# A change to a kernel

A Trainium2 kernel in raw Bass for eight cores. Each change is traced through the code before it is run; then its result is given, and at the end why.

## The inputs

From the reference program:

~~~python
D_MODEL = 1024
BATCH = 8
SEQ = 2048
DEPTH = 1
MIX_WIDTH = D_MODEL
CONV_WIDTH = D_MODEL // 2
ATTN_WIDTH = MIX_WIDTH - CONV_WIDTH
N_DIFF_HEADS = 4
DIFF_HEAD_DIM = ATTN_WIDTH // (2 * N_DIFF_HEADS)
DIFF_V_DIM = 2 * DIFF_HEAD_DIM
CONV_KERNEL = 31
CONV_PAD = (CONV_KERNEL - 1) // 2
ROPE_THETA = 10000.0
Q_BLOCK = 128
EPS = 1e-6
LN_EPS = 1e-5
IN_COLS = 3 * CONV_WIDTH + 4 * ATTN_WIDTH
def setup_inputs(seed: int = 0) -> dict:
    key = jax.random.key(seed)
    ks = jax.random.split(key, 18)
    f32 = jnp.float32
    nrm = lambda k, shape, sc: jax.random.normal(k, shape, f32) * sc
    return {
        "x": nrm(ks[0], (BATCH, SEQ, D_MODEL), 1.0),
        "norm_g": 1.0 + nrm(ks[1], (DEPTH, D_MODEL), 0.02),
        "w_in": nrm(ks[2], (DEPTH, D_MODEL, IN_COLS), D_MODEL ** -0.5),
        "conv_w": nrm(ks[3], (DEPTH, CONV_KERNEL, CONV_WIDTH), CONV_KERNEL ** -0.5),
        "conv_b": nrm(ks[4], (DEPTH, CONV_WIDTH), 0.02),
        "conv_ln_g": 1.0 + nrm(ks[5], (DEPTH, CONV_WIDTH), 0.02),
        "conv_ln_b": nrm(ks[6], (DEPTH, CONV_WIDTH), 0.02),
        "w_pw": nrm(ks[7], (DEPTH, CONV_WIDTH, CONV_WIDTH), CONV_WIDTH ** -0.5),
        "b_pw": nrm(ks[8], (DEPTH, CONV_WIDTH), 0.02),
        "lambda_q1": nrm(ks[9], (DEPTH, DIFF_HEAD_DIM), 0.1),
        "lambda_k1": nrm(ks[10], (DEPTH, DIFF_HEAD_DIM), 0.1),
        "lambda_q2": nrm(ks[11], (DEPTH, DIFF_HEAD_DIM), 0.1),
        "lambda_k2": nrm(ks[12], (DEPTH, DIFF_HEAD_DIM), 0.1),
        "head_norm_g": 1.0 + nrm(ks[13], (DEPTH, DIFF_V_DIM), 0.02),
        "w_out": nrm(ks[14], (DEPTH, MIX_WIDTH, D_MODEL), MIX_WIDTH ** -0.5),
        "final_norm_g": 1.0 + nrm(ks[15], (D_MODEL,), 0.02),
    }
~~~

## The kernel

This version passes the check below.

~~~python
import numpy as np
import ml_dtypes
import concourse.bass as bass
import concourse.mybir as mybir
from concourse.bass_utils import run_bass_kernel_spmd
F32 = mybir.dt.float32
BF16 = mybir.dt.bfloat16
ALU = mybir.AluOpType
AF = mybir.ActivationFunctionType
AX = mybir.AxisListType
S = 2048
D = 1024
C = 512
NT = S // 128
NCORES = 8
KW = 31
PADL = 16
UW = PADL + S + 16
EPS = 1e-6
LN_EPS = 1e-5
LAM_INIT = 0.2
VW = 130
NP = NT // 2
NG_ITERS = 32 * NP
def build():
    nc = bass.Bass("TRN2", target_bir_lowering=False)
    def din(name, shape, dt=F32):
        return nc.dram_tensor(name, shape, dt, kind="ExternalInput").ap()
    x = din("x", [S, D])
    norm_g = din("norm_g", [8, 128])
    w_in = din("w_in", [D, 3584])
    conv_w = din("conv_w", [KW * 4, 128])
    conv_b = din("conv_b", [4, 128])
    ln_g = din("ln_g", [4, 128])
    ln_b = din("ln_b", [4, 128])
    w_pw = din("w_pw", [C, C])
    b_pw = din("b_pw", [4, 128])
    lq1 = din("lq1", [1, 64])
    lk1 = din("lk1", [1, 64])
    lq2 = din("lq2", [1, 64])
    lk2 = din("lk2", [1, 64])
    head_g = din("head_g", [1, 128])
    w_out = din("w_out", [D, D])
    fin_g = din("fin_g", [1, D])
    c_identb = din("c_identb", [128, 128], BF16)
    c_identf = din("c_identf", [128, 128])
    c_rot = din("c_rot", [128, 128], BF16)
    c_ones = din("c_ones", [128, 128], BF16)
    c_cos = din("c_cos", [128, S])
    c_sin = din("c_sin", [128, S])
    out = nc.dram_tensor("out", [S, D], F32, kind="ExternalOutput").ap()
    off = [16512]
    def sb(name, shape, dt, at=None):
        nbytes = int(np.prod(shape[1:])) * (2 if dt == BF16 else 4)
        if at is None:
            at = off[0]
            off[0] += (nbytes + 63) // 64 * 64
        return nc.alloc_sbuf_tensor_at(name, shape, dt, offset=at), at
    identb, _ = sb("identb", [128, 128], BF16)
    identf, _ = sb("identf", [128, 128], F32)
    rotm, _ = sb("rotm", [128, 128], BF16)
    onesm, _ = sb("onesm", [128, 128], BF16)
    rows_c, _ = sb("rows_c", [8, 128], F32)
    colv, _ = sb("colv", [128, 160], F32)
    lam4, _ = sb("lam4", [128, 4, 64], F32)
    small, _ = sb("small", [128, 256], F32)
    cT0, _ = sb("cT0", [128, S], F32)
    cwh, _ = sb("cwh", [128, 4, 32], F32)
    wpw, _ = sb("wpw", [128, 4, C], BF16)
    hT, hT_at = sb("hT", [128, 8, S], BF16)
    xs, xs_at = sb("xs", [128, 4, D], F32)
    uT, uT_at = sb("uT", [128, 4, UW], BF16)
    sga, _ = sb("sga", [128, 4, S], BF16)
    Gt, G_at = sb("Gt", [128, NT, 512], BF16)
    QT, QT_at = sb("QT", [128, 4, S], BF16)
    KT, KT_at = sb("KT", [128, 4, S], BF16)
    Vg, V_at = sb("Vg", [128, NT, 4, VW], BF16)
    wsl, W_at = sb("wsl", [128, 3, 8, 512], BF16)
    rt1, _ = sb("rt1", [128, 2, 512], F32)
    rt2, _ = sb("rt2", [128, 2, 512], F32)
    junk, T_at = sb("junk", [128, D], BF16)
    xnb, _ = sb("xnb", [128, 2, D], BF16)
    thb, _ = sb("thb", [128, 2, 512], F32)
    qbb, _ = sb("qbb", [128, 2, 512], BF16)
    assert off[0] <= 229376, off[0]
    yT = hT
    yb, _ = sb("yb", [128, NT, 512], BF16, at=hT_at)
    cosT, _ = sb("cosT", [128, S], F32, at=xs_at)
    sinT, _ = sb("sinT", [128, S], F32, at=xs_at + 8192)
    Eb, _ = sb("Eb", [128, 3, 2, 512], BF16, at=xs_at)
    at_t, _ = sb("at_t", [128, 2, 4, 128], F32, at=xs_at + 6144)
    at_o, _ = sb("at_o", [128, 2, 4, 128], F32, at=xs_at + 6144 + 4096)
    cTl = [cT0, sb("cT1", [128, S], F32, at=T_at)[0], sb("cT2", [128, S], F32, at=W_at)[0],
           sb("cT3", [128, S], F32, at=W_at + 8192)[0]]
    rows_a, _ = sb("rows_a", [128, 128], F32, at=QT_at)
    rows_b, _ = sb("rows_b", [32, 128], F32, at=QT_at + 512)
    fgB, _ = sb("fgB", [128, D], F32, at=uT_at)
    cb, _ = sb("cb", [128, 4, S], BF16, at=hT_at + 16384)
    csql = [sb("csq%d" % i, [128, S], BF16, at=uT_at + i * UW * 2)[0] for i in range(4)]
    sT, _ = sb("sT", [128, 4, S], BF16, at=V_at)
    wout, _ = sb("wout", [128, 8, D], BF16, at=G_at)
    ln_r, _ = sb("ln_r", [128, 4, 512], F32, at=QT_at)
    ln_n, _ = sb("ln_n", [128, 4, 512], F32, at=QT_at + 8192)
    ln_v, _ = sb("ln_v", [128, 2, 512], F32, at=KT_at + 4096)
    ln_x, _ = sb("ln_x", [128, 4, 512], F32, at=KT_at + 8192)
    rbuf, _ = sb("rbuf", [128, 3, D], F32, at=W_at + 16384)
    junk5, _ = sb("junk5", [128, D], BF16, at=W_at + 28672)
    PA = nc.alloc_psum_tensor("PA", [128, 4, 512], F32)
    PB = nc.alloc_psum_tensor("PB", [128, 4, 512], F32)
    PBb = PB[:].bitcast(BF16)
    pe, act, dve, pool, sp = nc.tensor, nc.scalar, nc.vector, nc.gpsimd, nc.sync
    sem = nc.alloc_semaphore
    d_c0, d_const, d_cs, d_wpw, d_wout, d_fg = [sem("d_" + n) for n in ("c0", "const", "cs", "wpw", "wout", "fg")]
    d_x = [sem("d_x%d" % i) for i in range(4)]
    d_w = [sem("d_w%d" % i) for i in range(3)]
    d_o = [sem("d_out%d" % i) for i in range(3)]
    s_pro, s_xtp, s_pj, s_rot, s_sc, s_pv, s_st, s_ybt, s_pw, s_po = [
        sem("pe_" + n) for n in ("pro", "xtp", "proj", "rot", "score", "pv", "stat", "ybt", "pw", "po")]
    s_rms, s_lam, s_th, s_sga, s_qb, s_v, s_g, s_e, s_epi, s_la, s_sil, s_ybe, s_f = [
        sem("act_" + n) for n in ("rms", "lam", "tanh", "sga", "qb", "v", "gate", "exp", "epi", "lnstat", "silu",
                                  "ybe", "fin")]
    s_cst, s_xn, s_hT, s_u, s_t1, s_t2, s_dr, s_red, s_lv, s_npd, s_ya, s_res, s_out = [
        sem("dve_" + n) for n in ("const", "xn", "hT", "u", "t1", "t2", "drain", "red", "lnstat", "norm", "ya", "res",
                                  "out")]
    s_tap = [sem("dve_tap%d" % i) for i in range(4)]
    s_mem, s_add, s_cb, s_sq, s_tail, s_npp = [
        sem("pool_" + n) for n in ("memset", "rope", "cb", "sq", "tail", "norm")]
    SS1, RS1 = 0, 16
    LAMC = 40
    ZR = 48
    NZ = 64
    SSA = 72
    LNA = 80
    RSA = 88
    SS5, LN5, RS5 = 96, 112, 128
    CB, LG, LB, BP, NG = 124, 128, 132, 136, 140
    xv = x.rearrange("(t p) d -> t p d", p=128)
    ov = out.rearrange("(t p) d -> t p d", p=128)
    w_v = w_in.rearrange("(dt p) c -> p dt c", p=128)
    SLABS = [
        [(512, 256), (0, 256)],
        [(768, 256), (256, 256)],
        [(1024, 512)],
        [(1536, 512)],
        [(2048, 512)],
        [(2560, 512)],
        [(3072, 512)],
    ]
    SLAB_VALUE = [32, 32, 16, 48, 48, 32, 64]
    EARLY_TAPS = [0, 12, 14, 4, 4, 14, 14]
    neglam = small[:, LAMC + 5:LAMC + 6]
    def early_taps(si, i):
        n = EARLY_TAPS[si]
        base = sum(EARLY_TAPS[:si])
        return range(base + i * n // 16, base + (i + 1) * n // 16)
    def late_taps(sr, i):
        k = 5 * sr + i
        return range(62 + k, 63 + k) if k < 62 else range(0)
    def cb_units(sr):
        if sr < 12:
            return range(sr, sr + 1)
        return range(12 + 2 * (sr - 12), 14 + 2 * (sr - 12)) if sr < 14 else range(0)
    def prog_pe():
        pe.wait_ge(d_c0, 48)
        pe.matmul(PA[:, 1, 0:8], lhsT=rows_c[0:8, :], rhs=identf[0:8, 0:8], start=True, stop=True).then_inc(s_pro, 1)
        for t in range(NT):
            b = t % 2
            pe.wait_ge(s_xn, t + 1)
            if t >= 2:
                pe.wait_ge(s_hT, t - 1)
            for dt in range(8):
                ins = pe.transpose(PBb[:, 2 + b, dt * 128:(dt + 1) * 128], xnb[:, b, dt * 128:(dt + 1) * 128],
                                   identb[:])
            ins.then_inc(s_xtp, 1)
        pe.wait_ge(d_const, 16 * 12)
        pe.wait_ge(s_cst, 1)
        pe.matmul(PA[:, 0, 0:124], lhsT=rows_a[0:124, :], rhs=identf[0:124, 0:124], start=True, stop=True)
        pe.matmul(PA[:, 1, 0:17], lhsT=rows_b[0:17, :], rhs=identf[0:17, 0:17], start=True,
                  stop=True).then_inc(s_pro, 1)
        def wait_acc_free(g):
            if g < 4:
                pe.wait_ge(s_cst, 2)
                return
            g -= 4
            if g < 32:
                pe.wait_ge(s_u if g % 2 else s_th, g // 2 + 1)
            elif g < 48:
                pe.wait_ge(s_sga, g - 31)
            elif g < 80:
                pe.wait_ge(s_qb, g - 47)
                pe.wait_ge(s_t1, g - 47)
            elif g < 96:
                pe.wait_ge(s_v, g - 79)
            else:
                pe.wait_ge(s_g, g - 95)
        def fm_group(g, slot, col, tc):
            wait_acc_free(g)
            if g < 16:
                pe.wait_ge(s_hT, 4 * tc + 4)
            for dt in range(8):
                ins = pe.matmul(PA[:, g % 4, :], lhsT=wsl[:, slot, dt, col * 128:(col + 1) * 128],
                                rhs=hT[:, dt, tc * 512:(tc + 1) * 512], start=(dt == 0), stop=(dt == 7))
            ins.then_inc(s_pj, 1)
        def tm_group(g, slot, tt):
            wait_acc_free(g)
            for dt in range(8):
                ins = pe.matmul(PA[:, g % 4, :], lhsT=hT[:, dt, tt * 128:(tt + 1) * 128],
                                rhs=wsl[:, slot, dt, :], start=(dt == 0), stop=(dt == 7))
            ins.then_inc(s_pj, 1)
        def rot(n):
            b = n % 2
            pe.wait_ge(s_qb, n + 1)
            if n >= 2:
                pe.wait_ge(s_t2, n - 1)
            pe.matmul(PB[:, b, :], lhsT=rotm[:], rhs=qbb[:, b, :], start=True, stop=True).then_inc(s_rot, 1)
        for si in range(2):
            pe.wait_ge(d_w[si % 3], SLAB_VALUE[si])
            for tc in range(4):
                for cl in range(2):
                    g = 16 * si + 4 * tc + 2 * cl
                    fm_group(g, si, cl, tc)
                    fm_group(g + 1, si, 2 + cl, tc)
        pe.wait_ge(d_w[2], SLAB_VALUE[2])
        for i in range(16):
            fm_group(32 + i, 2, i % 4, i // 4)
        pe.wait_ge(d_const, 16 * 12)
        for n in range(32):
            if n % 16 == 0:
                pe.wait_ge(d_w[n // 16], SLAB_VALUE[3 + n // 16])
            fm_group(48 + n, n // 16, n % 4, n % 16 // 4)
            if n > 0:
                rot(n - 1)
        pe.wait_ge(d_w[2], SLAB_VALUE[5])
        rot(31)
        for tt in range(NT):
            tm_group(80 + tt, 2, tt)
        pe.wait_ge(d_w[0], SLAB_VALUE[6])
        for tt in range(NT):
            tm_group(96 + tt, 0, tt)
        def scores(g):
            r, p = g // NP, g % NP
            h, q8 = r // 8, r % 8
            if g >= 2:
                pe.wait_ge(s_e, g - 1)
            for kp in range(2):
                kt = 2 * p + kp
                for j in range(2):
                    ins = pe.matmul(PA[:, 2 * (g % 2) + j, kp * 256:(kp + 1) * 256],
                                    lhsT=KT[64 * j:64 * j + 64, h, kt * 128:(kt + 1) * 128],
                                    rhs=QT[64 * j:64 * j + 64, h, q8 * 256:(q8 + 1) * 256], start=True, stop=True,
                                    skip_group_check=True)
            ins.then_inc(s_sc, 1)
        def pv(g):
            r, p = g // NP, g % NP
            h, st = r // 8, r % 2
            if p == 0 and r >= 2:
                pe.wait_ge(s_dr, 5 * (r - 1))
            pe.wait_ge(s_e, g + 1)
            for kp in range(2):
                kt = 2 * p + kp
                for j in range(2):
                    for q2 in range(2):
                        ins = pe.matmul(PB[:, 2 * st + q2, j * 256:j * 256 + 129],
                                        lhsT=Eb[:, g % 3, j, kp * 256 + q2 * 128:kp * 256 + (q2 + 1) * 128],
                                        rhs=Vg[:, kt, h, 0:129], start=(kt == 0 and j == 0), stop=(kt == NT - 1),
                                        skip_group_check=True)
            ins.then_inc(s_pv, 1)
        pe.wait_ge(s_g, 16)
        pe.wait_ge(s_t2, 32)
        pe.wait_ge(s_hT, 16)
        pe.wait_ge(s_add, 32)
        scores(0)
        for g in range(NG_ITERS):
            if g + 1 < NG_ITERS:
                scores(g + 1)
            if g > 0:
                pv(g - 1)
        pv(NG_ITERS - 1)
        pe.wait_ge(s_cb, 16)
        pe.wait_ge(s_e, NG_ITERS)
        for tc in range(4):
            pr = tc % 2
            sl = slice(tc * 512, (tc + 1) * 512)
            if tc >= 2:
                pe.wait_ge(s_la, 3 * (tc - 2) + 1)
                pe.wait_ge(s_lv, 2 * (tc - 2) + 2)
            for ct in range(4):
                pe.matmul(PA[:, 2 * pr, :], lhsT=onesm[:], rhs=cb[:, ct, sl], start=(ct == 0), stop=(ct == 3))
            for ct in range(4):
                ins = pe.matmul(PA[:, 2 * pr + 1, :], lhsT=onesm[:], rhs=csql[ct][:, sl], start=(ct == 0),
                                stop=(ct == 3))
            ins.then_inc(s_st, 1)
        pe.wait_ge(s_tail, 32)
        pe.wait_ge(s_dr, 160)
        for pi in range(NP):
            b = pi % 2
            if pi >= 2:
                pe.wait_ge(s_ybe, pi - 1)
            for tl in range(2):
                for hh in range(4):
                    ins = pe.transpose(PBb[:, b, (tl * 4 + hh) * 128:(tl * 4 + hh + 1) * 128],
                                       yb[:, pi * 2 + tl, hh * 128:(hh + 1) * 128], identb[:])
            ins.then_inc(s_ybt, 1)
        def pw_chunk(tc):
            sl = slice(tc * 512, (tc + 1) * 512)
            for et in range(4):
                n = 4 * tc + et
                pe.wait_ge(s_sil, 4 * tc + 4)
                if n >= 2:
                    pe.wait_ge(s_ya, n - 1)
                for ct in range(4):
                    ins = pe.matmul(PB[:, 2 + n % 2, :], lhsT=wpw[:, ct, et * 128:(et + 1) * 128], rhs=sT[:, ct, sl],
                                    start=(ct == 0), stop=(ct == 3))
                ins.then_inc(s_pw, 1)
        def out_tile(t):
            a = t % 2
            pe.wait_ge(s_ya, 4 * (t // 4) + 4)
            if t < 2:
                pe.wait_ge(s_lv, 8)
                pe.wait_ge(s_la, 12)
            else:
                pe.wait_ge(s_res, t - 1)
            for half in range(2):
                for ft in range(8):
                    ins = pe.matmul(PA[:, 2 * a + half, :], lhsT=yT[:, ft, t * 128:(t + 1) * 128],
                                    rhs=wout[:, ft, half * 512:(half + 1) * 512], start=(ft == 0), stop=(ft == 7))
            ins.then_inc(s_po, 1)
        pe.wait_ge(d_wpw, 16)
        for tc in range(3):
            pw_chunk(tc)
        pe.wait_ge(s_ybe, 8)
        pe.wait_ge(d_wout, 16)
        out_tile(0)
        out_tile(1)
        pw_chunk(3)
        for t in range(2, NT):
            out_tile(t)
    def prog_act():
        for dst, src in ((identb[:], c_identb), (identf[:], c_identf), (rows_c[0:8, :], norm_g)):
            act.dma_start(out=dst, in_=src).then_inc(d_c0, 16)
        for t in range(NT):
            act.wait_ge(d_x[t % 4], 16 * (t // 4 + 1))
            act.activation(out=junk[:], in_=xs[:, t % 4, :], func=AF.Square,
                           accum_out=small[:, SS1 + t:SS1 + t + 1]).then_inc(s_rms, 1)
            act.wait_ge(s_rms, 3 * t + 1)
            act.activation(out=small[:, RS1 + t:RS1 + t + 1], in_=small[:, SS1 + t:SS1 + t + 1],
                           func=AF.Ln, scale=1.0 / D, bias=EPS).then_inc(s_rms, 1)
            act.wait_ge(s_rms, 3 * t + 2)
            act.activation(out=small[:, RS1 + t:RS1 + t + 1], in_=small[:, RS1 + t:RS1 + t + 1],
                           func=AF.Exp, scale=-0.5).then_inc(s_rms, 1)
        act.wait_ge(s_cst, 5)
        act.activation(out=small[:, LAMC + 2:LAMC + 4], in_=small[:, LAMC:LAMC + 2], func=AF.Exp).then_inc(s_lam, 1)
        for p in range(16):
            act.wait_ge(s_pj, 2 * p + 1)
            if p >= 2:
                act.wait_ge(s_u, p - 1)
            act.activation(out=thb[:, p % 2, :], in_=PA[:, 2 * p % 4, :], func=AF.Tanh, scale=0.5).then_inc(s_th, 1)
        for i in range(16):
            act.wait_ge(s_pj, 33 + i)
            act.activation(out=sga[:, i % 4, i // 4 * 512:(i // 4 + 1) * 512], in_=PA[:, i % 4, :],
                           func=AF.Silu).then_inc(s_sga, 1)
        for n in range(32):
            act.wait_ge(s_pj, 49 + n)
            if n >= 2:
                act.wait_ge(s_rot, n - 1)
            act.activation(out=qbb[:, n % 2, :], in_=PA[:, n % 4, :], func=AF.Copy).then_inc(s_qb, 1)
        act.wait_ge(s_mem, 1)
        for tt in range(NT):
            act.wait_ge(s_pj, 81 + tt)
            act.activation(out=Vg[:, tt, :, 0:128], in_=PA[:, tt % 4, :].rearrange("p (h e) -> p h e", h=4),
                           func=AF.Copy).then_inc(s_v, 1)
        for tt in range(NT):
            act.wait_ge(s_pj, 97 + tt)
            act.activation(out=Gt[:, tt, :], in_=PA[:, tt % 4, :], func=AF.Silu).then_inc(s_g, 1)
        def epilogue(sr):
            rb = sr % 2
            act.wait_ge(s_red, sr + 1)
            act.activation(out=small[:, LNA + 4 * rb:LNA + 4 * rb + 4], in_=small[:, SSA + 4 * rb:SSA + 4 * rb + 4],
                           func=AF.Ln, scale=1.0 / 128, bias=EPS).then_inc(s_epi, 1)
            act.wait_ge(s_epi, 2 * sr + 1)
            act.activation(out=small[:, RSA + 4 * rb:RSA + 4 * rb + 4], in_=small[:, LNA + 4 * rb:LNA + 4 * rb + 4],
                           func=AF.Exp, scale=-0.5).then_inc(s_epi, 1)
        act.wait_ge(s_add, 32)
        for g in range(NG_ITERS):
            act.wait_ge(s_sc, g + 1)
            if g >= 3:
                act.wait_ge(s_pv, g - 2)
            act.activation(out=Eb[:, g % 3, :, :], in_=PA[:, 2 * (g % 2):2 * (g % 2) + 2, :], func=AF.Exp,
                           scale=0.125).then_inc(s_e, 1)
            if g % 16 == 9 and g >= 16:
                epilogue(g // 16 - 1)
        act.wait_ge(s_pv, NG_ITERS)
        for tc in range(4):
            act.wait_ge(s_st, tc + 1)
            if tc >= 2:
                act.wait_ge(s_la, 3 * (tc - 2) + 2)
            act.activation(out=ln_v[:, tc % 2, :], in_=PA[:, 2 * (tc % 2), :], func=AF.Square).then_inc(s_la, 1)
            act.wait_ge(s_lv, 2 * tc + 1)
            act.activation(out=ln_r[:, tc, :], in_=ln_v[:, tc % 2, :], func=AF.Ln, bias=LN_EPS).then_inc(s_la, 1)
            act.wait_ge(s_la, 3 * tc + 2)
            act.activation(out=ln_r[:, tc, :], in_=ln_r[:, tc, :], func=AF.Exp, scale=-0.5).then_inc(s_la, 1)
        epilogue(15)
        def norm_silu(tc):
            sl = slice(tc * 512, (tc + 1) * 512)
            for ct in range(4):
                if ct == 1:
                    act.wait_ge(s_npp, 2 * tc + 2)
                else:
                    act.wait_ge(s_npd, 6 * tc + (2, 0, 4, 6)[ct])
                act.activation(out=sT[:, ct, sl], in_=ln_x[:, ct, :], func=AF.Silu,
                               scale=colv[:, LG + ct:LG + ct + 1],
                               bias=colv[:, LB + ct:LB + ct + 1]).then_inc(s_sil, 1)
        norm_silu(0)
        act.wait_ge(s_st, 4)
        for pi in range(NP):
            act.wait_ge(s_ybt, pi + 1)
            act.activation(out=yT[:, 4:8, pi * 256:(pi + 1) * 256].rearrange("p h (t i) -> p t h i", t=2),
                           in_=PBb[:, pi % 2, :].rearrange("p (t h i) -> p t h i", t=2, h=4), func=AF.Copy,
                           scale=colv[:, 149:150]).then_inc(s_ybe, 1)
        for tc in range(1, 4):
            norm_silu(tc)
        for t in range(NT):
            act.wait_ge(s_res, t + 1)
            act.activation(out=junk5[:], in_=rbuf[:, t % 3, :], func=AF.Square,
                           accum_out=small[:, SS5 + t:SS5 + t + 1]).then_inc(s_f, 1)
            act.wait_ge(s_f, 3 * t + 1)
            act.activation(out=small[:, LN5 + t:LN5 + t + 1], in_=small[:, SS5 + t:SS5 + t + 1], func=AF.Ln,
                           scale=1.0 / D, bias=EPS).then_inc(s_f, 1)
            act.wait_ge(s_f, 3 * t + 2)
            act.activation(out=small[:, RS5 + t:RS5 + t + 1], in_=small[:, LN5 + t:LN5 + t + 1], func=AF.Exp,
                           scale=-0.5).then_inc(s_f, 1)
    def prog_dve():
        dve.wait_ge(s_pro, 1)
        dve.tensor_copy(out=colv[:, NG:NG + 8], in_=PA[:, 1, 0:8]).then_inc(s_cst, 1)
        def normalise(t):
            dve.wait_ge(s_rms, 3 * t + 3)
            dve.wait_ge(d_x[t % 4], 16 * (t // 4 + 1))
            if t >= 2:
                dve.wait_ge(s_xtp, t - 1)
            dve.tensor_scalar(out=xnb[:, t % 2, :], in0=xs[:, t % 4, :], scalar1=small[:, RS1 + t:RS1 + t + 1],
                              scalar2=None, op0=ALU.mult).then_inc(s_xn, 1)
        def evacuate_hT(t):
            dve.wait_ge(s_xtp, t + 1)
            dve.wait_ge(s_cst, 1)
            dve.tensor_tensor(out=hT[:, :, t * 128:(t + 1) * 128],
                              in0=PBb[:, 2 + t % 2, :].rearrange("p (dt i) -> p dt i", dt=8),
                              in1=colv[:, NG:NG + 8].unsqueeze(2).to_broadcast([128, 8, 128]),
                              op=ALU.mult).then_inc(s_hT, 1)
        normalise(0)
        for t in range(1, NT):
            normalise(t)
            evacuate_hT(t - 1)
        evacuate_hT(NT - 1)
        dve.wait_ge(s_pro, 2)
        dve.tensor_copy(out=colv[:, 0:124], in_=PA[:, 0, 0:124])
        dve.tensor_copy(out=colv[:, 124:140], in_=PA[:, 1, 0:16])
        dve.tensor_scalar(out=colv[:, 149:150], in0=PA[:, 1, 16:17], scalar1=1.0 - LAM_INIT, scalar2=None,
                          op0=ALU.mult).then_inc(s_cst, 1)
        dve.wait_ge(s_cst, 2)
        dve.tensor_scalar(out=cwh[:, :, 0:KW], in0=colv[:, 0:124].rearrange("p (j ct) -> p ct j", ct=4),
                          scalar1=0.5, scalar2=None, op0=ALU.mult).then_inc(s_cst, 1)
        dve.wait_ge(d_const, 16 * 12)
        dve.tensor_tensor(out=lam4[:, 0, :], in0=lam4[:, 0, :], in1=lam4[:, 1, :], op=ALU.mult)
        dve.tensor_tensor(out=lam4[:, 2, :], in0=lam4[:, 2, :], in1=lam4[:, 3, :], op=ALU.mult).then_inc(s_cst, 1)
        dve.wait_ge(s_cst, 4)
        dve.tensor_reduce(out=small[:, LAMC:LAMC + 2], in_=lam4[:].rearrange("p (a b) d -> p a b d", b=2)[:, :, 0, :],
                          axis=AX.X, op=ALU.add).then_inc(s_cst, 1)
        dve.wait_ge(s_lam, 1)
        dve.tensor_tensor(out=small[:, LAMC + 4:LAMC + 5], in0=small[:, LAMC + 3:LAMC + 4],
                          in1=small[:, LAMC + 2:LAMC + 3], op=ALU.subtract).then_inc(s_cst, 1)
        dve.wait_ge(s_cst, 6)
        dve.tensor_scalar(out=neglam, in0=small[:, LAMC + 4:LAMC + 5], scalar1=-LAM_INIT, scalar2=None,
                          op0=ALU.add).then_inc(s_cst, 1)
        dve.wait_ge(s_cst, 7)
        def tap(k):
            ct, j = k // KW, k % KW
            src = uT[:, ct, PADL - 15 + j:PADL - 15 + j + S]
            if j > 0:
                dve.wait_ge(s_tap[ct], j)
                dve.scalar_tensor_tensor(out=cTl[ct][:], in0=src, scalar=cwh[:, ct, j:j + 1], in1=cTl[ct][:],
                                         op0=ALU.mult, op1=ALU.add).then_inc(s_tap[ct], 1)
                return
            if ct == 0:
                dve.wait_ge(s_mem, 3)
            elif ct == 1:
                dve.wait_ge(s_xtp, 16)
            else:
                dve.wait_ge(s_pj, 112)
            dve.wait_ge(s_u, 8 if ct == 0 else 16)
            dve.tensor_scalar(out=cTl[ct][:], in0=src, scalar1=cwh[:, ct, 0:1],
                              scalar2=colv[:, CB + ct:CB + ct + 1], op0=ALU.mult,
                              op1=ALU.add).then_inc(s_tap[ct], 1)
        for p in range(16):
            dve.wait_ge(s_pj, 2 * p + 2)
            dve.wait_ge(s_th, p + 1)
            ct, tc = p // 8 * 2 + p % 2, p % 8 // 2
            dve.scalar_tensor_tensor(out=uT[:, ct, PADL + tc * 512:PADL + (tc + 1) * 512], in0=thb[:, p % 2, :],
                                     scalar=1.0, in1=PA[:, (2 * p + 1) % 4, :], op0=ALU.add,
                                     op1=ALU.mult).then_inc(s_u, 1)
            if p >= 8 and p % 2:
                for i in range(4):
                    for k in early_taps(1, 4 * tc + i):
                        tap(k)
        for i in range(16):
            for k in early_taps(2, i):
                tap(k)
        def rope_sin(n):
            dve.wait_ge(s_rot, n + 1)
            dve.tensor_tensor(out=rt2[:, n % 2, :], in0=PB[:, n % 2, :],
                              in1=sinT[:, n % 16 // 4 * 512:(n % 16 // 4 + 1) * 512], op=ALU.mult).then_inc(s_t2, 1)
        dve.wait_ge(d_cs, 32)
        for n in range(32):
            tc = n % 16 // 4
            if n > 0:
                rope_sin(n - 1)
            dve.wait_ge(s_pj, 49 + n)
            dve.wait_ge(s_qb, n + 1)
            if n >= 2:
                dve.wait_ge(s_add, n - 1)
            dve.tensor_tensor(out=rt1[:, n % 2, :], in0=PA[:, n % 4, :], in1=cosT[:, tc * 512:(tc + 1) * 512],
                              op=ALU.mult).then_inc(s_t1, 1)
            for k in early_taps(3 + n // 16, n % 16):
                tap(k)
        rope_sin(31)
        for i in range(32):
            for k in early_taps(5 + i // 16, i % 16):
                tap(k)
        def drain(r):
            st, sr, hh = r % 2, r // 2, r % 2
            rb = sr % 2
            Ov = PB[:, 2 * st:2 * st + 2, :].rearrange("p b (j c) -> p b j c", j=2)
            zr = small[:, ZR + 8 * rb + 4 * hh:ZR + 8 * rb + 4 * hh + 4].rearrange("p (b j) -> p b j", j=2)
            nzc = small[:, NZ + 4 * rb + 2 * hh:NZ + 4 * rb + 2 * hh + 2]
            dve.wait_ge(s_pv, 8 * r + 8)
            if hh == 0 and sr >= 2:
                dve.wait_ge(s_tail, 2 * (sr - 1))
            dve.reciprocal(out=zr, in_=Ov[:, :, :, 128]).then_inc(s_dr, 1)
            dve.wait_ge(s_dr, 5 * r + 1)
            dve.tensor_scalar(out=nzc, in0=zr[:, :, 1], scalar1=neglam, scalar2=None, op0=ALU.mult).then_inc(s_dr, 1)
            dve.tensor_tensor(out=at_o[:, rb, 2 * hh:2 * hh + 2, :], in0=Ov[:, :, 0, 0:128],
                              in1=zr[:, :, 0].unsqueeze(2).to_broadcast([128, 2, 128]),
                              op=ALU.mult).then_inc(s_dr, 1)
            dve.wait_ge(s_dr, 5 * r + 3)
            for q2 in range(2):
                dve.scalar_tensor_tensor(out=at_o[:, rb, 2 * hh + q2, :], in0=Ov[:, q2, 1, 0:128],
                                         scalar=nzc[:, q2:q2 + 1], in1=at_o[:, rb, 2 * hh + q2, :], op0=ALU.mult,
                                         op1=ALU.add).then_inc(s_dr, 1)
        def square_sum(sr):
            rb = sr % 2
            dve.wait_ge(s_sq, sr + 1)
            dve.tensor_reduce(out=small[:, SSA + 4 * rb:SSA + 4 * rb + 4], in_=at_t[:, rb, :, :], axis=AX.X,
                              op=ALU.add).then_inc(s_red, 1)
        dve.wait_ge(s_add, 32)
        for g in range(NG_ITERS):
            sr, kk = g // 16, g % 16
            if g > 0 and g % 8 == 0:
                drain(g // 8 - 1)
            if kk == 4 and sr > 0:
                square_sum(sr - 1)
            if kk in (1, 3, 5, 7, 10):
                for k in late_taps(sr, (1, 3, 5, 7, 10).index(kk)):
                    tap(k)
        drain(31)
        for tc in range(4):
            dve.wait_ge(s_la, 3 * tc + 1)
            dve.tensor_tensor(out=ln_v[:, tc % 2, :], in0=PA[:, 2 * (tc % 2) + 1, :], in1=ln_v[:, tc % 2, :],
                              op=ALU.subtract).then_inc(s_lv, 1)
            dve.wait_ge(s_la, 3 * tc + 3)
            dve.scalar_tensor_tensor(out=ln_n[:, tc, :], in0=PA[:, 2 * (tc % 2), :], scalar=-1.0, in1=ln_r[:, tc, :],
                                     op0=ALU.mult, op1=ALU.mult).then_inc(s_lv, 1)
        def norm_pre(tc):
            sl = slice(tc * 512, (tc + 1) * 512)
            dve.wait_ge(s_la, 3 * tc + 3)
            dve.wait_ge(s_lv, 2 * tc + 2)
            for i, ct in enumerate((0, 2, 3)):
                if tc >= 1:
                    dve.wait_ge(s_sil, 4 * (tc - 1) + ct + 1)
                dve.tensor_tensor(out=ln_x[:, ct, :], in0=cTl[ct][:, sl], in1=ln_r[:, tc, :],
                                  op=ALU.mult).then_inc(s_npd, 1)
                dve.wait_ge(s_npd, 6 * tc + 2 * i + 1)
                dve.tensor_tensor(out=ln_x[:, ct, :], in0=ln_x[:, ct, :], in1=ln_n[:, tc, :],
                                  op=ALU.add).then_inc(s_npd, 1)
        def gate_conv(tc):
            sl = slice(tc * 512, (tc + 1) * 512)
            dve.wait_ge(s_ybt, 8)
            for et in range(4):
                n = 4 * tc + et
                dve.wait_ge(s_pw, n + 1)
                dve.scalar_tensor_tensor(out=yT[:, et, sl], in0=PB[:, 2 + n % 2, :],
                                         scalar=colv[:, BP + et:BP + et + 1], in1=sga[:, et, sl], op0=ALU.add,
                                         op1=ALU.mult).then_inc(s_ya, 1)
        def residual(t):
            dve.wait_ge(s_po, t + 1)
            dve.wait_ge(d_x[t % 4], 16 * (5 + t // 4))
            if t >= 3:
                dve.wait_ge(d_o[t % 3], 16 * (t // 3))
            dve.tensor_tensor(out=rbuf[:, t % 3, :].rearrange("p (a c) -> p a c", a=2),
                              in0=PA[:, 2 * (t % 2):2 * (t % 2) + 2, :],
                              in1=xs[:, t % 4, :].rearrange("p (a c) -> p a c", a=2), op=ALU.add).then_inc(s_res, 1)
        def final_norm(t):
            dve.wait_ge(s_f, 3 * t + 3)
            dve.scalar_tensor_tensor(out=rbuf[:, t % 3, :], in0=rbuf[:, t % 3, :],
                                     scalar=small[:, RS5 + t:RS5 + t + 1], in1=fgB[:], op0=ALU.mult,
                                     op1=ALU.mult).then_inc(s_out, 1)
        norm_pre(0)
        square_sum(15)
        norm_pre(1)
        gate_conv(0)
        norm_pre(2)
        gate_conv(1)
        norm_pre(3)
        gate_conv(2)
        residual(0)
        residual(1)
        dve.wait_ge(d_fg, 16)
        final_norm(0)
        gate_conv(3)
        for t in range(2, NT):
            residual(t)
            final_norm(t - 1)
        final_norm(NT - 1)
    def prog_pool():
        def load_slab(si):
            c0 = 0
            for cs, wd in SLABS[si]:
                pool.dma_start(out=wsl[:, si % 3, :, c0:c0 + wd], in_=w_v[:, :, cs:cs + wd]).then_inc(d_w[si % 3], 16)
                c0 += wd
        for si in range(3):
            load_slab(si)
        pool.dma_start(out=wpw[:], in_=w_pw.rearrange("(ct p) e -> p ct e", p=128)).then_inc(d_wpw, 16)
        pool.memset(Vg[:], 1.0).then_inc(s_mem, 1)
        pool.memset(uT[:, :, 0:PADL], 0.0).then_inc(s_mem, 1)
        pool.memset(uT[:, :, PADL + S:UW], 0.0).then_inc(s_mem, 1)
        for si in range(3):
            pool.wait_ge(s_pj, 16 * (si + 1))
            load_slab(si + 3)
        pool.wait_ge(s_pro, 2)
        for n in range(32):
            if n == 15:
                pool.wait_ge(s_pj, 64)
                load_slab(6)
            ct, tc = n % 4, n % 16 // 4
            pool.wait_ge(s_t2, n + 1)
            pool.wait_ge(s_t1, n + 1)
            if n < 16:
                pool.tensor_tensor(out=QT[:, ct, :].rearrange("p (i n) -> p n i", n=NT)[:, 4 * tc:4 * tc + 4, :],
                                   in0=rt1[:, n % 2, :].rearrange("p (n i) -> p n i", n=4),
                                   in1=rt2[:, n % 2, :].rearrange("p (n i) -> p n i", n=4),
                                   op=ALU.add).then_inc(s_add, 1)
            else:
                pool.tensor_tensor(out=KT[:, ct, tc * 512:(tc + 1) * 512], in0=rt1[:, n % 2, :],
                                   in1=rt2[:, n % 2, :], op=ALU.add).then_inc(s_add, 1)
        def square(sr):
            rb = sr % 2
            pool.wait_ge(s_dr, 10 * sr + 10)
            pool.tensor_tensor(out=at_t[:, rb, :, :], in0=at_o[:, rb, :, :], in1=at_o[:, rb, :, :],
                               op=ALU.mult).then_inc(s_sq, 1)
        def tail(sr):
            rb, h, qc = sr % 2, sr // 4, sr % 4
            pool.wait_ge(s_epi, 2 * sr + 2)
            pool.tensor_tensor(out=at_o[:, rb, :, :], in0=at_o[:, rb, :, :],
                               in1=small[:, RSA + 4 * rb:RSA + 4 * rb + 4].unsqueeze(2).to_broadcast([128, 4, 128]),
                               op=ALU.mult).then_inc(s_tail, 1)
            pool.wait_ge(s_tail, 2 * sr + 1)
            pool.tensor_tensor(out=yb[:, qc * 4:(qc + 1) * 4, h * 128:(h + 1) * 128], in0=at_o[:, rb, :, :],
                               in1=Gt[:, qc * 4:(qc + 1) * 4, h * 128:(h + 1) * 128], op=ALU.mult).then_inc(s_tail, 1)
        pool.wait_ge(s_g, 16)
        pool.wait_ge(s_pj, 112)
        for sr in range(16):
            if sr > 0:
                square(sr - 1)
                tail(sr - 1)
            for unit in cb_units(sr):
                ct, c = unit // 4, unit % 4
                sl = slice(c * 512, (c + 1) * 512)
                pool.wait_ge(s_tap[ct], KW)
                pool.tensor_copy(out=cb[:, ct, sl], in_=cTl[ct][:, sl])
                pool.tensor_tensor(out=csql[ct][:, sl], in0=cTl[ct][:, sl], in1=cTl[ct][:, sl],
                                   op=ALU.mult).then_inc(s_cb, 1)
        square(15)
        def norm_pre(tc):
            sl = slice(tc * 512, (tc + 1) * 512)
            pool.wait_ge(s_la, 3 * tc + 3)
            pool.wait_ge(s_lv, 2 * tc + 2)
            if tc >= 1:
                pool.wait_ge(s_sil, 4 * (tc - 1) + 2)
            pool.tensor_tensor(out=ln_x[:, 1, :], in0=cTl[1][:, sl], in1=ln_r[:, tc, :],
                               op=ALU.mult).then_inc(s_npp, 1)
            pool.wait_ge(s_npp, 2 * tc + 1)
            pool.tensor_tensor(out=ln_x[:, 1, :], in0=ln_x[:, 1, :], in1=ln_n[:, tc, :],
                               op=ALU.add).then_inc(s_npp, 1)
        norm_pre(0)
        tail(15)
        pool.wait_ge(s_tail, 32)
        pool.dma_start(out=wout[:], in_=w_out.rearrange("(ft p) d -> p ft d", p=128)).then_inc(d_wout, 16)
        for tc in range(1, 4):
            norm_pre(tc)
    def prog_sp():
        def load_x(t):
            sp.dma_start(out=xs[:, t % 4, :], in_=xv[t]).then_inc(d_x[t % 4], 16)
        for t in range(4):
            load_x(t)
        for dst, src in ((rotm[:], c_rot), (onesm[:], c_ones), (rows_a[0:124, :], conv_w), (rows_b[0:4, :], conv_b),
                         (rows_b[4:8, :], ln_g), (rows_b[8:12, :], ln_b), (rows_b[12:16, :], b_pw),
                         (rows_b[16:17, :], head_g), (lam4[:, 0, :], lq1.partition_broadcast(128)),
                         (lam4[:, 1, :], lk1.partition_broadcast(128)), (lam4[:, 2, :], lq2.partition_broadcast(128)),
                         (lam4[:, 3, :], lk2.partition_broadcast(128))):
            sp.dma_start(out=dst, in_=src).then_inc(d_const, 16)
        for t in range(4, NT):
            sp.wait_ge(s_xn, t - 3)
            sp.wait_ge(s_rms, 3 * (t - 4) + 1)
            load_x(t)
        sp.wait_ge(s_hT, 16)
        sp.dma_start(out=cosT[:], in_=c_cos).then_inc(d_cs, 16)
        sp.dma_start(out=sinT[:], in_=c_sin).then_inc(d_cs, 16)
        sp.wait_ge(s_tail, 32)
        sp.wait_ge(s_pv, NG_ITERS)
        sp.wait_ge(s_red, 16)
        for t in range(4):
            load_x(t)
        sp.wait_ge(s_st, 4)
        sp.dma_start(out=fgB[:], in_=fin_g.partition_broadcast(128)).then_inc(d_fg, 16)
        for t in range(NT + 1):
            if t + 4 < NT:
                sp.wait_ge(s_res, t + 1)
                load_x(t + 4)
            if t >= 1:
                sp.wait_ge(s_out, t)
                sp.dma_start(out=ov[t - 1], in_=rbuf[:, (t - 1) % 3, :]).then_inc(d_o[(t - 1) % 3], 16)
        sp.wait_ge(d_o[0], 96)
        sp.wait_ge(d_o[1], 80)
        sp.wait_ge(d_o[2], 80)
    prog_pe()
    prog_act()
    prog_dve()
    prog_pool()
    prog_sp()
    return nc
def _consts():
    idb = np.eye(128, dtype=np.float32).astype(ml_dtypes.bfloat16)
    idf = np.eye(128, dtype=np.float32)
    rot = np.zeros((128, 128), dtype=np.float32)
    for p2 in range(128):
        d = p2 % 64
        if d < 32:
            rot[p2 + 32, p2] = -1.0
        else:
            rot[p2 - 32, p2] = 1.0
    ones = np.full((128, 128), 1.0 / 512, dtype=np.float32).astype(ml_dtypes.bfloat16)
    half = 32
    inv_freq = (1.0 / (np.float32(10000.0) ** (np.arange(half, dtype=np.float32) * np.float32(2.0) / np.float32(64)))).astype(np.float32)
    pos = np.arange(S, dtype=np.float32)
    ang = (pos[None, :] * inv_freq[:, None]).astype(np.float32)
    idx = (np.arange(128) % 64) % 32
    cosT = np.cos(ang)[idx].astype(np.float32)
    sinT = np.sin(ang)[idx].astype(np.float32)
    return {"c_identb": idb, "c_identf": idf, "c_rot": rot.astype(ml_dtypes.bfloat16), "c_ones": ones,
            "c_cos": np.ascontiguousarray(cosT), "c_sin": np.ascontiguousarray(sinT)}
def kernel(x, norm_g, w_in, conv_w, conv_b, conv_ln_g, conv_ln_b, w_pw, b_pw, lambda_q1, lambda_k1,
           lambda_q2, lambda_k2, head_norm_g, w_out, final_norm_g):
    f = lambda a: np.ascontiguousarray(np.asarray(a, dtype=np.float32))
    shared = {
        "norm_g": f(norm_g).reshape(8, 128),
        "w_in": f(w_in).reshape(D, 3584),
        "conv_w": f(conv_w).reshape(KW * 4, 128),
        "conv_b": f(conv_b).reshape(4, 128),
        "ln_g": f(conv_ln_g).reshape(4, 128),
        "ln_b": f(conv_ln_b).reshape(4, 128),
        "w_pw": f(w_pw).reshape(C, C),
        "b_pw": f(b_pw).reshape(4, 128),
        "lq1": f(lambda_q1).reshape(1, 64),
        "lk1": f(lambda_k1).reshape(1, 64),
        "lq2": f(lambda_q2).reshape(1, 64),
        "lk2": f(lambda_k2).reshape(1, 64),
        "head_g": f(head_norm_g).reshape(1, 128),
        "w_out": f(w_out).reshape(D, D),
        "fin_g": f(final_norm_g).reshape(1, D),
    }
    shared.update(_consts())
    xf = f(x)
    in_maps = []
    for c in range(NCORES):
        m = dict(shared)
        m["x"] = np.ascontiguousarray(xf[c])
        in_maps.append(m)
    nc = build()
    res = run_bass_kernel_spmd(nc, in_maps, core_ids=list(range(NCORES)))
    outp = np.stack([np.asarray(res.results[c]["out"]) for c in range(NCORES)], axis=0).astype(np.float32)
    return outp
~~~

## The check

Each version is built for the chip and then run in the instruction-level simulator with its race detector on. The run must end, and the outputs must be finite and agree with the reference within bounds. A version can fail by a data race, a semaphore race, a deadlock, NaN or inf, wrong values, a read of memory that it has not written, or a refusal by the build. The simulator fills memory that was never written with NaN and refuses most reads of bytes that still belong to an earlier tile.

## Change 1, to the kernel above

~~~diff
--- before.py
+++ after.py
@@ -27,7 +27,7 @@
     def din(name, shape, dt=F32):
         return nc.dram_tensor(name, shape, dt, kind="ExternalInput").ap()
     x = din("x", [S, D])
-    norm_g = din("norm_g", [8, 128])
+    norm_g = din("norm_g", [1, D])
     w_in = din("w_in", [D, 3584])
     conv_w = din("conv_w", [KW * 4, 128])
     conv_b = din("conv_b", [4, 128])
@@ -60,7 +60,6 @@
     identf, _ = sb("identf", [128, 128], F32)
     rotm, _ = sb("rotm", [128, 128], BF16)
     onesm, _ = sb("onesm", [128, 128], BF16)
-    rows_c, _ = sb("rows_c", [8, 128], F32)
     colv, _ = sb("colv", [128, 160], F32)
     lam4, _ = sb("lam4", [128, 4, 64], F32)
     small, _ = sb("small", [128, 256], F32)
@@ -76,7 +75,7 @@
     KT, KT_at = sb("KT", [128, 4, S], BF16)
     Vg, V_at = sb("Vg", [128, NT, 4, VW], BF16)
     wsl, W_at = sb("wsl", [128, 3, 8, 512], BF16)
-    rt1, _ = sb("rt1", [128, 2, 512], F32)
+    rt1, rt1_at = sb("rt1", [128, 2, 512], F32)
     rt2, _ = sb("rt2", [128, 2, 512], F32)
     junk, T_at = sb("junk", [128, D], BF16)
     xnb, _ = sb("xnb", [128, 2, D], BF16)
@@ -94,6 +93,7 @@
            sb("cT3", [128, S], F32, at=W_at + 8192)[0]]
     rows_a, _ = sb("rows_a", [128, 128], F32, at=QT_at)
     rows_b, _ = sb("rows_b", [32, 128], F32, at=QT_at + 512)
+    ngB, _ = sb("ngB", [128, D], F32, at=rt1_at)
     fgB, _ = sb("fgB", [128, D], F32, at=uT_at)
     cb, _ = sb("cb", [128, 4, S], BF16, at=hT_at + 16384)
     csql = [sb("csq%d" % i, [128, S], BF16, at=uT_at + i * UW * 2)[0] for i in range(4)]
@@ -111,16 +111,18 @@
     pe, act, dve, pool, sp = nc.tensor, nc.scalar, nc.vector, nc.gpsimd, nc.sync
     sem = nc.alloc_semaphore
     d_c0, d_const, d_cs, d_wpw, d_wout, d_fg = [sem("d_" + n) for n in ("c0", "const", "cs", "wpw", "wout", "fg")]
+    d_ng = sem("d_ng")
+    d_hT = [sem("d_hT%d" % i) for i in range(4)]
     d_x = [sem("d_x%d" % i) for i in range(4)]
     d_w = [sem("d_w%d" % i) for i in range(3)]
     d_o = [sem("d_out%d" % i) for i in range(3)]
-    s_pro, s_xtp, s_pj, s_rot, s_sc, s_pv, s_st, s_ybt, s_pw, s_po = [
-        sem("pe_" + n) for n in ("pro", "xtp", "proj", "rot", "score", "pv", "stat", "ybt", "pw", "po")]
+    s_pro, s_pj, s_rot, s_sc, s_pv, s_st, s_ybt, s_pw, s_po = [
+        sem("pe_" + n) for n in ("pro", "proj", "rot", "score", "pv", "stat", "ybt", "pw", "po")]
     s_rms, s_lam, s_th, s_sga, s_qb, s_v, s_g, s_e, s_epi, s_la, s_sil, s_ybe, s_f = [
         sem("act_" + n) for n in ("rms", "lam", "tanh", "sga", "qb", "v", "gate", "exp", "epi", "lnstat", "silu",
                                   "ybe", "fin")]
-    s_cst, s_xn, s_hT, s_u, s_t1, s_t2, s_dr, s_red, s_lv, s_npd, s_ya, s_res, s_out = [
-        sem("dve_" + n) for n in ("const", "xn", "hT", "u", "t1", "t2", "drain", "red", "lnstat", "norm", "ya", "res",
+    s_cst, s_xn, s_u, s_t1, s_t2, s_dr, s_red, s_lv, s_npd, s_ya, s_res, s_out = [
+        sem("dve_" + n) for n in ("const", "xn", "u", "t1", "t2", "drain", "red", "lnstat", "norm", "ya", "res",
                                   "out")]
     s_tap = [sem("dve_tap%d" % i) for i in range(4)]
     s_mem, s_add, s_cb, s_sq, s_tail, s_npp = [
@@ -133,7 +135,7 @@
     LNA = 80
     RSA = 88
     SS5, LN5, RS5 = 96, 112, 128
-    CB, LG, LB, BP, NG = 124, 128, 132, 136, 140
+    CB, LG, LB, BP = 124, 128, 132, 136
     xv = x.rearrange("(t p) d -> t p d", p=128)
     ov = out.rearrange("(t p) d -> t p d", p=128)
     w_v = w_in.rearrange("(dt p) c -> p dt c", p=128)
@@ -161,25 +163,14 @@
             return range(sr, sr + 1)
         return range(12 + 2 * (sr - 12), 14 + 2 * (sr - 12)) if sr < 14 else range(0)
     def prog_pe():
-        pe.wait_ge(d_c0, 48)
-        pe.matmul(PA[:, 1, 0:8], lhsT=rows_c[0:8, :], rhs=identf[0:8, 0:8], start=True, stop=True).then_inc(s_pro, 1)
-        for t in range(NT):
-            b = t % 2
-            pe.wait_ge(s_xn, t + 1)
-            if t >= 2:
-                pe.wait_ge(s_hT, t - 1)
-            for dt in range(8):
-                ins = pe.transpose(PBb[:, 2 + b, dt * 128:(dt + 1) * 128], xnb[:, b, dt * 128:(dt + 1) * 128],
-                                   identb[:])
-            ins.then_inc(s_xtp, 1)
+        pe.wait_ge(d_c0, 32)
         pe.wait_ge(d_const, 16 * 12)
-        pe.wait_ge(s_cst, 1)
         pe.matmul(PA[:, 0, 0:124], lhsT=rows_a[0:124, :], rhs=identf[0:124, 0:124], start=True, stop=True)
         pe.matmul(PA[:, 1, 0:17], lhsT=rows_b[0:17, :], rhs=identf[0:17, 0:17], start=True,
                   stop=True).then_inc(s_pro, 1)
         def wait_acc_free(g):
             if g < 4:
-                pe.wait_ge(s_cst, 2)
+                pe.wait_ge(s_cst, 1)
                 return
             g -= 4
             if g < 32:
@@ -196,7 +187,8 @@
         def fm_group(g, slot, col, tc):
             wait_acc_free(g)
             if g < 16:
-                pe.wait_ge(s_hT, 4 * tc + 4)
+                for k in range(4):
+                    pe.wait_ge(d_hT[k], 16 * tc + 16)
             for dt in range(8):
                 ins = pe.matmul(PA[:, g % 4, :], lhsT=wsl[:, slot, dt, col * 128:(col + 1) * 128],
                                 rhs=hT[:, dt, tc * 512:(tc + 1) * 512], start=(dt == 0), stop=(dt == 7))
@@ -267,7 +259,6 @@
             ins.then_inc(s_pv, 1)
         pe.wait_ge(s_g, 16)
         pe.wait_ge(s_t2, 32)
-        pe.wait_ge(s_hT, 16)
         pe.wait_ge(s_add, 32)
         scores(0)
         for g in range(NG_ITERS):
@@ -336,7 +327,7 @@
         for t in range(2, NT):
             out_tile(t)
     def prog_act():
-        for dst, src in ((identb[:], c_identb), (identf[:], c_identf), (rows_c[0:8, :], norm_g)):
+        for dst, src in ((identb[:], c_identb), (identf[:], c_identf)):
             act.dma_start(out=dst, in_=src).then_inc(d_c0, 16)
         for t in range(NT):
             act.wait_ge(d_x[t % 4], 16 * (t // 4 + 1))
@@ -348,7 +339,7 @@
             act.wait_ge(s_rms, 3 * t + 2)
             act.activation(out=small[:, RS1 + t:RS1 + t + 1], in_=small[:, RS1 + t:RS1 + t + 1],
                            func=AF.Exp, scale=-0.5).then_inc(s_rms, 1)
-        act.wait_ge(s_cst, 5)
+        act.wait_ge(s_cst, 4)
         act.activation(out=small[:, LAMC + 2:LAMC + 4], in_=small[:, LAMC:LAMC + 2], func=AF.Exp).then_inc(s_lam, 1)
         for p in range(16):
             act.wait_ge(s_pj, 2 * p + 1)
@@ -430,48 +421,37 @@
             act.activation(out=small[:, RS5 + t:RS5 + t + 1], in_=small[:, LN5 + t:LN5 + t + 1], func=AF.Exp,
                            scale=-0.5).then_inc(s_f, 1)
     def prog_dve():
-        dve.wait_ge(s_pro, 1)
-        dve.tensor_copy(out=colv[:, NG:NG + 8], in_=PA[:, 1, 0:8]).then_inc(s_cst, 1)
+        dve.wait_ge(d_ng, 16)
         def normalise(t):
             dve.wait_ge(s_rms, 3 * t + 3)
             dve.wait_ge(d_x[t % 4], 16 * (t // 4 + 1))
             if t >= 2:
-                dve.wait_ge(s_xtp, t - 1)
-            dve.tensor_scalar(out=xnb[:, t % 2, :], in0=xs[:, t % 4, :], scalar1=small[:, RS1 + t:RS1 + t + 1],
-                              scalar2=None, op0=ALU.mult).then_inc(s_xn, 1)
-        def evacuate_hT(t):
-            dve.wait_ge(s_xtp, t + 1)
-            dve.wait_ge(s_cst, 1)
-            dve.tensor_tensor(out=hT[:, :, t * 128:(t + 1) * 128],
-                              in0=PBb[:, 2 + t % 2, :].rearrange("p (dt i) -> p dt i", dt=8),
-                              in1=colv[:, NG:NG + 8].unsqueeze(2).to_broadcast([128, 8, 128]),
-                              op=ALU.mult).then_inc(s_hT, 1)
-        normalise(0)
-        for t in range(1, NT):
+                dve.wait_ge(d_hT[(t - 2) % 4], 16 * ((t - 2) // 4 + 1))
+            dve.scalar_tensor_tensor(out=xnb[:, t % 2, :], in0=xs[:, t % 4, :], scalar=small[:, RS1 + t:RS1 + t + 1],
+                                     in1=ngB[:], op0=ALU.mult, op1=ALU.mult).then_inc(s_xn, 1)
+        for t in range(NT):
             normalise(t)
-            evacuate_hT(t - 1)
-        evacuate_hT(NT - 1)
-        dve.wait_ge(s_pro, 2)
+        dve.wait_ge(s_pro, 1)
         dve.tensor_copy(out=colv[:, 0:124], in_=PA[:, 0, 0:124])
         dve.tensor_copy(out=colv[:, 124:140], in_=PA[:, 1, 0:16])
         dve.tensor_scalar(out=colv[:, 149:150], in0=PA[:, 1, 16:17], scalar1=1.0 - LAM_INIT, scalar2=None,
                           op0=ALU.mult).then_inc(s_cst, 1)
-        dve.wait_ge(s_cst, 2)
+        dve.wait_ge(s_cst, 1)
         dve.tensor_scalar(out=cwh[:, :, 0:KW], in0=colv[:, 0:124].rearrange("p (j ct) -> p ct j", ct=4),
                           scalar1=0.5, scalar2=None, op0=ALU.mult).then_inc(s_cst, 1)
         dve.wait_ge(d_const, 16 * 12)
         dve.tensor_tensor(out=lam4[:, 0, :], in0=lam4[:, 0, :], in1=lam4[:, 1, :], op=ALU.mult)
         dve.tensor_tensor(out=lam4[:, 2, :], in0=lam4[:, 2, :], in1=lam4[:, 3, :], op=ALU.mult).then_inc(s_cst, 1)
-        dve.wait_ge(s_cst, 4)
+        dve.wait_ge(s_cst, 3)
         dve.tensor_reduce(out=small[:, LAMC:LAMC + 2], in_=lam4[:].rearrange("p (a b) d -> p a b d", b=2)[:, :, 0, :],
                           axis=AX.X, op=ALU.add).then_inc(s_cst, 1)
         dve.wait_ge(s_lam, 1)
         dve.tensor_tensor(out=small[:, LAMC + 4:LAMC + 5], in0=small[:, LAMC + 3:LAMC + 4],
                           in1=small[:, LAMC + 2:LAMC + 3], op=ALU.subtract).then_inc(s_cst, 1)
-        dve.wait_ge(s_cst, 6)
+        dve.wait_ge(s_cst, 5)
         dve.tensor_scalar(out=neglam, in0=small[:, LAMC + 4:LAMC + 5], scalar1=-LAM_INIT, scalar2=None,
                           op0=ALU.add).then_inc(s_cst, 1)
-        dve.wait_ge(s_cst, 7)
+        dve.wait_ge(s_cst, 6)
         def tap(k):
             ct, j = k // KW, k % KW
             src = uT[:, ct, PADL - 15 + j:PADL - 15 + j + S]
@@ -483,7 +463,8 @@
             if ct == 0:
                 dve.wait_ge(s_mem, 3)
             elif ct == 1:
-                dve.wait_ge(s_xtp, 16)
+                for k in range(4):
+                    dve.wait_ge(d_hT[k], 64)
             else:
                 dve.wait_ge(s_pj, 112)
             dve.wait_ge(s_u, 8 if ct == 0 else 16)
@@ -698,7 +679,12 @@
     def prog_sp():
         def load_x(t):
             sp.dma_start(out=xs[:, t % 4, :], in_=xv[t]).then_inc(d_x[t % 4], 16)
-        for t in range(4):
+        def transpose_h(t):
+            sp.wait_ge(s_xn, t + 1)
+            sp.dma_start_transpose(out=hT[:, :, t * 128:(t + 1) * 128], in_=xnb[:, t % 2, :]).then_inc(d_hT[t % 4], 16)
+        load_x(0)
+        sp.dma_start(out=ngB[:], in_=norm_g.partition_broadcast(128)).then_inc(d_ng, 16)
+        for t in range(1, 4):
             load_x(t)
         for dst, src in ((rotm[:], c_rot), (onesm[:], c_ones), (rows_a[0:124, :], conv_w), (rows_b[0:4, :], conv_b),
                          (rows_b[4:8, :], ln_g), (rows_b[8:12, :], ln_b), (rows_b[12:16, :], b_pw),
@@ -710,7 +696,10 @@
             sp.wait_ge(s_xn, t - 3)
             sp.wait_ge(s_rms, 3 * (t - 4) + 1)
             load_x(t)
-        sp.wait_ge(s_hT, 16)
+            transpose_h(t - 4)
+        for t in range(NT - 4, NT):
+            transpose_h(t)
+        sp.wait_ge(s_rms, 48)
         sp.dma_start(out=cosT[:], in_=c_cos).then_inc(d_cs, 16)
         sp.dma_start(out=sinT[:], in_=c_sin).then_inc(d_cs, 16)
         sp.wait_ge(s_tail, 32)
@@ -760,7 +749,7 @@
            lambda_q2, lambda_k2, head_norm_g, w_out, final_norm_g):
     f = lambda a: np.ascontiguousarray(np.asarray(a, dtype=np.float32))
     shared = {
-        "norm_g": f(norm_g).reshape(8, 128),
+        "norm_g": f(norm_g).reshape(1, D),
         "w_in": f(w_in).reshape(D, 3584),
         "conv_w": f(conv_w).reshape(KW * 4, 128),
         "conv_b": f(conv_b).reshape(4, 128),
~~~

### Trace

1. The diff in order.
   - `norm_g` becomes `[1, D]`, and `rows_c` goes.
   - `rt1_at` is named, and `ngB` [128, D] F32 is placed at `rt1_at`.
   - Semaphores `d_ng` and `d_hT[0..3]` come in; `s_xtp` and `s_hT` go, as does the column constant `NG`.
   - `prog_pe`: `d_c0` wait 48→32; the norm_g matmul (with its `s_pro` increment) and the PE transposes go; the `s_cst` wait before the `rows_a` matmul goes and the one in `wait_acc_free` is renumbered 2→1; `fm_group` waits on four `d_hT`; the `s_hT` wait before `scores(0)` goes.
   - `prog_act`: one DMA fewer; `s_cst` 5→4.
   - `prog_dve`: the norm_g copy and `evacuate_hT` go; `normalise` uses `scalar_tensor_tensor` with `ngB`; `s_pro` 2→1; `s_cst` waits each drop by one; `tap` for ct 1 waits on `d_hT`.
   - `prog_sp`: `ngB` load, `transpose_h`, and a `s_rms` 48 wait.
   - Host: `norm_g` reshape.

2. `ngB`. It is 1024*4 = 4096 bytes, and `rt1` is 2*512*4 = 4096 bytes, so it fits exactly. It is written by `sp.dma_start(out=ngB[:], ...).then_inc(d_ng, 16)`. DVE runs `dve.wait_ge(d_ng, 16)` before `normalise(0)`, so the first read follows the landing. `rt1` is first written by DVE after `dve.wait_ge(s_pj, 49)`. That PE count needs `d_hT[k]` at 64, hence all 16 `s_xn` increments. The last `ngB` read has therefore completed. Closed.

3. The new DVE instruction has `xs` F32, a `[128,1]` F32 scalar, `ngB` F32 and a bf16 output. All start at partition 0 in SBUF, so the differing-quadrant hazard of two SBUF inputs does not arise. `d_x` and `s_rms` waits cover the inputs. Closed.

4. `xnb` reuse. At t = 0 and 1 there is no wait. At t = 2 the wait is `d_hT[0] >= 16`, the transpose of tile 0, the previous owner of slot 0. At t = 9 it is `d_hT[3] >= 32`, for tile 7, the second user of that semaphore. At t = 15 it is `d_hT[1] >= 64`, for tile 13. All match.
   Can two increments of one `d_hT` be in flight? Transpose t+4 waits for `s_xn >= t+5`, and DVE had to pass `normalise(t+2)`, which waited for transpose t. So each semaphore has one DMA at a time, and no wait is met by a mixture.

5. Does SP block against DVE in the first section? At SP t = 4, `s_xn >= 1` and `s_rms >= 1` come from tile 0; `load_x(4)` and transpose 0 follow. At t = 5, `s_xn >= 2` needs no transpose; transpose 1 follows. At t = 6, `s_xn >= 3` needs transpose 0, already issued. At t = 15, `s_xn >= 12` needs transpose 9, issued at t = 13. Then tiles 12 to 15 wait for `s_xn` 13 to 16; `normalise(15)` needs transpose 13, issued just before. No cycle here.

6. The transpose itself. Source `xnb[:, t % 2, :]` is [128, 1024] bf16 in SBUF, and destination `hT[:, :, t*128:(t+1)*128]` is [128, 8, 128] bf16 in SBUF. The Trainium skill's DMA page asks for HWDGE, a 2-byte dtype, partitions a multiple of 16, 32-byte alignment and an SBUF destination. SP is HWDGE, 128 is a multiple of 16, `t*256` bytes and 2048-byte slots are aligned. Only SP transposes, so the warning on two transposing streams is not met. How the builder maps a 3-D destination is not in the printed lines; the natural result is dt-blocked columns, as before.

7. `fm_group`: for chunk tc the tiles are 4tc..4tc+3, and tile 4tc+k brings `d_hT[k]` to 16*(tc+1). The wait `16 * tc + 16` for each k agrees. Groups from 16 on follow in PE order after all four reached 64. Closed.

8. `s_cst`: the increments are now 1 after `colv`, 2 after `cwh`, 3 after `lam4`, 4 after the reduce, 5 after the subtract, 6 after `neglam`. The waits are 1 (PE banks and `cwh`), 3 (reduce), 4 (ACT), 5 and 6. Each names the right producer. `colv[:, 140:148]` has no reader left.

9. Overlays. `cT1` at `T_at` covers 8192 bytes: `junk` 2048, `xnb` 4096 and `thb` slot 0, 2048. The ct 1 tap waits for all `d_hT` at 64 and `s_u` at 16, which covers DMA reads of `xnb` and uses of `thb`; DVE's earlier `s_rms` waits cover `junk`. The inner loop rebinds `k`, yet `ct, j = k // KW, k % KW` is computed before it and `k` is unused after. `cosT`/`sinT` over `xs` follow `s_xn` 16 and `s_rms` 48, covering both readers. Closed.

10. `s_pro`. Increments before the change: the norm_g matmul and the `rows_b` matmul, two in total. The first was deleted. What remains is the single `stop=True).then_inc(s_pro, 1)` on the `PA[:, 1, 0:17]` matmul, so the final value is 1. DVE's wait became 1. What other wait uses it? `prog_pool` has, after `load_slab(si + 3)`:
    `pool.wait_ge(s_pro, 2)`
    Does any hunk touch that line? The hunks go from old line 483 (in `tap`, DVE) to old line 698 (in `prog_sp`), with offset -19 on both sides of the gap. Nothing in `prog_pool` is altered. The line stays at 2, and no other instruction increments `s_pro`.

11. The consequence. Pool issues slabs 0 to 5, `wpw` and the memsets, then passes its `s_pj` waits at 16, 32 and 48. It stops at `s_pro >= 2` with the value at 1 for ever. `s_add` stays at 0 and `load_slab(6)` is never issued. In the rope loop DVE at n = 2 runs `dve.wait_ge(s_add, 1)` and stops, after `s_t1` reached 2 and `s_t2` reached 2. PE then needs group 54's bank freed (g-4 = 50, so `s_t1 >= 3`) and stops. ACT stops at a later `s_pj`, and SP at `s_tail >= 32`. Every program is blocked and no DMA is left that could release one.

12. Weighing. Data and semaphore orderings in the new transpose path close in steps 2 to 9, so no race precedes the stall. The operands look legal, with the builder's transpose shape rule the only unprinted point. The stall of step 10 is certain on every schedule, and is reached before any output is written. The forecast is a deadlock: Pool waits for a second `s_pro` increment that was removed with the norm_g matmul.

Verdict before the run: it deadlocks (chance of passing: 2 in 100).

### Result

The version deadlocked.

~~~text
DeadlockException: Deadlock detected!
simulate(): machine quiescent with 5 timeline(s) still parked — deadlock:
  Core 0: PL is stuck at I-7845 (EventSemaphore, just before kernel.py:627): pe_pro (Sem121) is 1 and must be >= 2. Everything found on this core that adds to it has run; PE I-97 (Matmult, kernel.py:169) is the last in program order.
  Core 0: ACT is stuck at I-5610 (EventSemaphore, just before kernel.py:357): pe_proj (Sem122) is 54 and must be >= 55. PE I-677 (Matmult, kernel.py:193) would add 1, but comes 11 instructions after I-666, where PE is stuck; 57 more instructions would add to it.
  Core 0: DVE is stuck at I-6948 (EventSemaphore, just before kernel.py:501): pool_rope (Sem160) is 0 and must be >= 1. PL I-7848 (TensorTensor, kernel.py:627) would add 1, but comes 3 instructions after I-7845, where PL is stuck; 31 more instructions would add to it.
  Core 0: PE is stuck at I-666 (EventSemaphore, just before kernel.py:207): dve_t2 (Sem147) is 2 and must be >= 3. DVE I-6951 (TensorTensor, kernel.py:490) would add 1, but comes 3 instructions after I-6948, where DVE is stuck; 29 more instructions would add to it.
  Core 0: SP is stuck at I-8203 (EventSemaphore, just before kernel.py:681): pool_tail (Sem163) is 0 and must be >= 32. PL I-7952 (TensorTensor, kernel.py:642) would add 1, but comes 107 instructions after I-7845, where PL is stuck; 31 more instructions would add to it.
~~~

## Trying a fix

Step 10 of the trace found this fault. The message's PL wait, `pe_pro` at 1 and needing 2, is `pool.wait_ge(s_pro, 2)` in `prog_pool`; Matmult I-97 is the one increment left. The ACT, DVE, PE and SP entries are the stall that step 11 predicts.

~~~diff
--- before.py
+++ after.py
@@ -616,5 +616,5 @@
             pool.wait_ge(s_pj, 16 * (si + 1))
             load_slab(si + 3)
-        pool.wait_ge(s_pro, 2)
+        pool.wait_ge(s_pro, 1)
         for n in range(32):
             if n == 15:
~~~

Count 1 is now the `rows_b` matmul, which PE issues after the `rows_a` matmul, so Pool still writes `QT` over both only after they are read. The wait can always be met, and slab 6 and the rope sums follow. The main risk is values: the 3-D destination of `dma_start_transpose` must give column blocks in the order that `w_v` expects. The other renumbered waits and the overlays recount correctly, so a pass is likely. Chance of passing: 86 in 100.

The patched version passed the check.

The run confirms the count of 1, and with it the values through the transposes; the patched version was not run on a chip. The patch cures the fault and gives up no overlap and no part of the change: Pool still waits for the matmul that reads `rows_b`. The try is wrong to count the PE entry in "the stall that step 11 predicts": step 11 names `s_t1 >= 3` at group 54, while the message has `dve_t2`, needing 3, in `rot(4)`.

## Why change 1 failed

A wait for at least a count above the total of all increments never ends; this rule comes from the code and the message. Before the change two matmuls in `prog_pe` incremented `s_pro`, so Pool's wait for 2 was met. A chip would hang too: the Trainium skill's page on debugging hangs lists unsatisfiable semaphore waits as a cause (not run).

The trace in hindsight. The forecast was right, by the real cause. Step 10 decided it: it counted the removed increment and found Pool's wait outside every hunk.

Step 11 is false on PE: "PE then needs group 54's bank freed (g-4 = 50, so `s_t1 >= 3`) and stops". In iteration n = 5 the loop issues `fm_group(53)` and then `rot(4)`, before group 54, and `rot(4)` already waits for `s_t2` at 3 and finds 2. Step 11 also puts slabs 3 to 5 before Pool's `s_pj` waits; in the code each `load_slab(si + 3)` follows its own wait, which changes nothing in the forecast.

Step 6 left the builder's handling of the 3-D transpose destination open, with "the natural result" a guess. The patched version settles it for build and simulator, and its run reports no race in the new orderings of steps 2 to 9.

To carry over. When a change deletes an instruction that increments a counting semaphore, list every wait on that semaphore in all engine programs, unedited ones included. Check for each that the new total reaches it and that its count still stands for the producer that it needs.
